# Transformer block with sliding-window and forgetting attention, feed-forward and pooling stages

A Trainium2 kernel in Tile, and a series of changes to it. Each change is traced through the code, then its result is given.

The kernel issues its instructions in program order under `tc.manual_schedule()`, while Tile supplies the semaphores and gives tiles their slots. Weights arrive as 1024-column pages on `nc.sync`, are split into a high and a low F32R part by the scalar engine and by the vector or GpSimd engine, and are multiplied as three products that accumulate in PSUM. Attention is a list of 32 `Swa` units followed by 32 `Fox` units, whose stages `s0` to `s3` run at the lags named in `LAGS`; between them `feed` advances projection generators called fillers. `Pending` holds sequences of deferred steps, and each tick runs one step of every sequence, so that splits and stores are issued a little after the matmuls they follow. Attention results, gates and row data pass through DRAM tiles such as `oa_dram`, `ob_dram`, `gate_dram` and `x2_dram` on the way to the later parts that load them.

## The inputs

The reference program's inputs, by name, type and shape:

~~~text
x: float32 [1, 1024, 1024]
p: float32 [1, 1, 1024, 256]
g_mix: float32 [1, 1024]
w_in: float32 [1, 1024, 4360]
b_forget: float32 [1, 8]
swa_sinks: float32 [1, 8]
w_br_swa: float32 [1, 512, 1024]
w_br_fox: float32 [1, 512, 1024]
w_mix_out: float32 [1, 1024, 1024]
g_mlp: float32 [1, 1024]
w_ff1: float32 [1, 1024, 4096]
w_ff2: float32 [1, 4096, 1024]
g_ple: float32 [1, 1024]
w_ple_gate: float32 [1, 1024, 1024]
w_ple_proj: float32 [1, 256, 1024]
g_final: float32 [1024]
norm_w_2: float32 [1, 1024]
pool_in_w_2: float32 [1, 1024, 2048]
pool_group_w_2: float32 [1, 4, 256, 256]
pool_group_b_2: float32 [1, 4, 256]
pool_scale_2: float32 [1, 1024]
pool_out_w_2: float32 [1, 1024, 1024]
gla_in_w_2: float32 [0, 1024, 3088]
gla_gk_w_2: float32 [0, 16, 512]
gla_gk_b_2: float32 [0, 512]
gla_head_norm_w_2: float32 [0, 256]
gla_out_w_2: float32 [0, 1024, 1024]
final_norm_w_2: float32 [1024]
~~~

## The kernel

This version passes the check below. Parts that the changes do not touch are left out, as marked.

~~~python
from contextlib import ExitStack
from itertools import chain
import numpy as np
import concourse.bass as bass
import concourse.tile as tile
from concourse import mybir
from concourse._compat import with_exitstack
F32 = mybir.dt.float32
F32R = mybir.dt.float32r
ACTF = mybir.ActivationFunctionType
ALU = mybir.AluOpType
P = 128
S = 1024
D = 1024
KT = D // P
NH = S // 512
HD = 64
HEADS = 8
DFF = 4096
CH = 4
NCHUNK = DFF // (CH * P)
EPS = 1e-6
BIG = 3.0e38
PAGES = 44
NT2 = 12
IN_ORDER = [("s", 2), ("s", 3)]
# ... lines 27 to 30 left out
class Pending:
    def __init__(self):
        self.seqs = []
    def defer(self, *steps):
        self.seqs.append(list(steps))
    def tick(self):
        for seq in list(self.seqs):
            seq.pop(0)()
            if not seq:
                self.seqs.remove(seq)
    def flush(self):
        while self.seqs:
            self.tick()
@with_exitstack
def block_kernel(ctx: ExitStack, tc: tile.TileContext, a: dict):
    nc = tc.nc
    pg = ctx.enter_context(tc.tile_pool(name="pg", bufs=PAGES))
    t2p = ctx.enter_context(tc.tile_pool(name="t2p", bufs=NT2))
    cst = ctx.enter_context(tc.tile_pool(name="cst", bufs=1))
    sm = ctx.enter_context(tc.tile_pool(name="sm", bufs=8))
    dmp = ctx.enter_context(tc.tile_pool(name="dmp", bufs=2))
    psp = ctx.enter_context(tc.tile_pool(name="psp", bufs=8, space=bass.MemoryType.PSUM))
    drm = ctx.enter_context(tc.tile_pool(name="drm", bufs=1, space=bass.MemoryType.DRAM))
    ctx.enter_context(tc.manual_schedule())
    uid = [0]
    def nop():
        pass
    def nm(s):
        uid[0] += 1
        return f"{s}_{uid[0]}"
    def page(dt=F32, name="pg"):
        return pg.tile([P, 1024], dt, tag="pg", name=nm(name))
    def half(dt=F32, name="t2"):
        return t2p.tile([P, 512], dt, tag="t2", name=nm(name))
    def bank(name="ps"):
        return psp.tile([P, 512], F32, tag="ps", name=nm(name))
    def small(n, name="sm"):
        return sm.tile([P, n], F32, tag=f"sm{n}", name=nm(name))
    def f32(ap):
        return ap.bitcast(F32)
    V, A, G, T = nc.vector, nc.scalar, nc.gpsimd, nc.tensor
    pend = Pending()
    defer, tick = pend.defer, pend.tick
    def mm(out, lhsT, rhs, start, stop):
        T.matmul(out, lhsT=lhsT, rhs=rhs, start=start, stop=stop)
    def load(out, in_):
        nc.sync.dma_start(out=out, in_=in_)
    def store(out, in_):
        defer(nop, nop, nop, lambda: nc.sync.dma_start(out=out, in_=in_))
    def const(name, shape):
        t = cst.tile(shape, F32, name=name)
        load(t, a[name])
        return t
    units = []
    def add_units(name, n):
        first = len(units)
        for i in range(n):
            units.append(a[name][i])
        return list(range(first, first + n))
    U_first = add_units("w_first", 4)
    U_in = add_units("w_in", 30)
    U_plep = add_units("w_plep", 2)
    U_bra = add_units("w_bra", 4)
    U_brb = add_units("w_brb", 4)
    U_mix = add_units("w_mix", 8)
    U_ff1, U_ff2 = [], []
    for c in range(NCHUNK):
        for i in range(CH):
            U_ff1.append(len(units))
            units.append(a["w_ff1"][c * CH + i])
        for i in range(CH):
            U_ff2.append(len(units))
            units.append(a["w_ff2"][c * CH + i])
    U_pleg = add_units("w_pleg", 8)
    U_pin, U_grp = [], []
    for i in range(16):
        U_pin.append(len(units))
        units.append(a["w_pin"][i])
        if i in (3, 11):
            U_grp.append(len(units))
            units.append(a["w_grp"][len(U_grp) - 1])
    U_pout = add_units("w_pout", 8)
    raw, hi_t, lo_t = {}, {}, {}
    ptr = {"dma": 0, "split": 0}
    pool_share = {"n": 0}
    fast = U_first + U_ff2[:CH] + U_pin[:3] + U_grp
    def w_dma(i):
        while ptr["dma"] <= min(i, len(units) - 1):
            j = ptr["dma"]
            raw[j] = page(F32, "wr")
            load(raw[j], units[j])
            ptr["dma"] += 1
    def w_lo(j):
        pool_share["n"] += 1
        eng = V if pool_share["n"] % 3 == 0 or j in fast else G
        eng.tensor_tensor(out=lo_t[j], in0=raw.pop(j), in1=f32(hi_t[j]), op=ALU.subtract)
    def w_split(j, now=False):
        hi_t[j] = page(F32R, "wh")
        lo_t[j] = page(F32R, "wl")
        def s_hi():
            A.copy(out=hi_t[j], in_=raw[j])
        def s_lo():
            w_lo(j)
        if now:
            s_hi()
            s_lo()
        else:
            defer(s_hi, s_lo)
    def w_ahead(split_to, dma_to, now=False):
        w_dma(max(dma_to, split_to))
        while ptr["split"] <= min(split_to, len(units) - 1):
            w_split(ptr["split"], now)
            ptr["split"] += 1
    def w_need(i):
        w_ahead(i, i, now=True)
        while i in raw:
            tick()
        return hi_t[i], lo_t[i]
    def w_drop(i):
        del hi_t[i], lo_t[i]
    mhalf = cst.tile([P, 1], F32, name="mhalf")
    G.memset(mhalf, -0.5)
    A.activation(out=small(1, "warm"), in_=mhalf, func=ACTF.Square)
    gmix = const("g_mix", [P, KT])
    xT, uh, ul = {}, {}, {}
    def prep_x(k):
        uh[k], ul[k] = page(F32R, "uh"), page(F32R, "ul")
        for c in ([slice(0, 512), slice(512, 1024)] if k == 0 else [slice(0, 1024)]):
            A.activation(out=uh[k][:, c], in_=xT[k][:, c], func=ACTF.Identity, scale=gmix[:, k:k + 1])
            V.scalar_tensor_tensor(out=ul[k][:, c], in0=xT[k][:, c], scalar=gmix[:, k:k + 1], in1=f32(uh[k][:, c]),
                                   op0=ALU.mult, op1=ALU.subtract)
    def sq_x(k):
        A.activation(out=xT[k], in_=xT[k], func=ACTF.Square)
        if k:
            V.tensor_tensor(out=xT[0], in0=xT[0], in1=xT[k], op=ALU.add)
            del xT[k]
    raw[0], xT[0] = page(F32, "wr"), page(F32, "xT")
    ptr["dma"] = 1
    for t, src in ((xT[0], a["xT"][0]), (raw[0], units[0])):
        load(t[:, 0:512], src[:, 0:512])
    load(xT[0][:, 512:1024], a["xT"][0][:, 512:1024])
    load(raw[0][:, 512:1024], units[0][:, 512:1024])
    for k in range(1, KT):
        if k % 2 == 0:
            w_dma(k // 2)
        xT[k] = page(F32, "xT")
        load(xT[k], a["xT"][k])
    ident = const("ident", [P, P])
    tri = const("tri", [P, P])
    ones = cst.tile([P, P], F32, name="ones")
    G.memset(ones, 1.0)
    wf_raw = half(F32, "wfr")
    load(wf_raw[:, 0:64], a["w_f"])
    wf = page(F32R, "wf")
    wfv = wf.rearrange("p (k c) -> p k c", k=KT)
    def prep_forget():
        G.memset(f32(wf), 0.0)
        rv = wf_raw[:, 0:64].rearrange("p (k c) -> p k c", k=KT)
        A.copy(out=wfv[:, :, 0:8], in_=rv)
        V.tensor_tensor(out=wfv[:, :, 8:16], in0=rv, in1=f32(wfv[:, :, 0:8]), op=ALU.subtract)
    bfor = const("b_forget", [P, HEADS])
    sink = const("sinks", [P, HEADS])
    cmask = const("cmask", [P, P])
    poolb = const("pool_b", [P, KT])
    pools = const("pool_s", [P, KT])
    rcnt = const("rcnt", [P, 64])
    def rsqrt_mean(ss, r=None):
        n = ss.shape[1]
        t = small(n, "rt")
        V.tensor_scalar(out=t, in0=ss, scalar1=1.0 / D, scalar2=EPS, op0=ALU.mult, op1=ALU.add)
        r = small(n, "rr") if r is None else r
        G.tensor_tensor(out=r, in0=t, in1=mhalf.to_broadcast([P, n]), op=ALU.pow)
        return r
    grp_ps = [[bank("g0") for _ in range(2)] for _ in range(3)]
    def first_cols(k, m):
        c = slice((k % 2) * 512 + m * P, (k % 2) * 512 + (m + 1) * P)
        return hi_t[k // 2][:, c], lo_t[k // 2][:, c]
    r_b = page(F32, "r_b")
    r1 = cst.tile([P, KT], F32, name="r1")
    def root_x():
        ps = bank("ss")
        for t in range(KT):
            mm(ps[:, t:t + 1], xT[0][:, t * P:(t + 1) * P], ones[:, 0:1], True, True)
        rsqrt_mean(ps[:, 0:KT], r1)
        xT.clear()
    def spread(r, dst, hf):
        ps = bank("rb")
        for j in range(4):
            t = hf * 4 + j
            T.matmul(ps[:, j * P:(j + 1) * P], lhsT=r[:, t:t + 1].to_broadcast([P, P]), rhs=ident, start=True, stop=True)
        V.tensor_copy(out=dst[:, hf * 512:(hf + 1) * 512], in_=ps)
# ... lines 222 to 250 left out
    def act_pairs(h):
        return [(uh[k][:, h * 512:(h + 1) * 512], ul[k][:, h * 512:(h + 1) * 512]) for k in range(KT)]
    def ws_half(ps, wts, acts):
        n = len(wts)
        for k in range(n):
            (wh, wl), (xh, xl) = wts[k], acts[k]
            mm(ps, wh, xh, k == 0, False)
            mm(ps, wh, xl, False, False)
            mm(ps, wl, xh, False, k == n - 1)
            yield 0.65
# ... lines 261 to 271 left out
    def drive(gen):
        for _ in gen:
            tick()
    def w_cols(u, nk=KT, c=P):
        hv = hi_t[u].rearrange("p (k c) -> p k c", k=nk)
        lv = lo_t[u].rearrange("p (k c) -> p k c", k=nk)
        return lambda m: [(hv[:, k, m * P:(m + 1) * P], lv[:, k, m * P:(m + 1) * P]) for k in range(nk)]
    def as_rows(ps, acts, wts):
        n = len(acts)
        for k in range(n):
# ... lines 282 to 288 left out
            yield 1.3
    def split_page(src, n=1, name="sp"):
        h, l = page(F32R, name + "h"), page(F32R, name + "l")
        A.copy(out=h, in_=src)
        V.tensor_tensor(out=l, in0=src, in1=f32(h), op=ALU.subtract)
        return h, l
    HS = [slice(0, 64), slice(64, 128)]
# ... lines 296 to 299 left out
        def s_hi():
            for hd in range(2):
                A.copy(out=tiles[hd][HS[hd], c], in_=t[HS[hd]])
        def s_lo():
            for hd in range(2):
                V.tensor_tensor(out=tiles[hd][HS[1 - hd], c], in0=t[HS[hd]],
                                in1=f32(tiles[hd][HS[hd], c]), op=ALU.subtract)
        return s_hi, s_lo
    def evac_q(ps, hf, tiles):
        defer(*evac_qk(ps, hf, -(HD ** -0.5), tiles))
    def evac_k(ps, hf, X, Y):
        s_hi, s_lo = evac_qk(ps, hf, 1.0, X)
        c = slice(hf * 512, (hf + 1) * 512)
        def s_swap():
            for hd in range(2):
                for i in range(2):
                    nc.sync.dma_start(out=f32(Y[hd][HS[i], c]), in_=f32(X[hd][HS[1 - i], c]))
        defer(s_hi, s_lo, s_swap)
    def evac_v(ps, hf):
        t = half(F32, "vT")
        c = slice(hf * 512, (hf + 1) * 512)
        V.tensor_tensor(out=t, in0=ps, in1=r_b[:, c], op=ALU.mult)
        return t
# ... lines 323 to 328 left out
        def s_hi():
            A.copy(out=dst[:, :, 0:HD], in_=src)
        def s_lo():
            V.tensor_tensor(out=dst[:, :, HD:P], in0=src, in1=f32(dst[:, :, 0:HD]), op=ALU.subtract)
# ... lines 333 to 339 left out
    def ev_first():
        for h in range(2):
            evac_k(grp_ps[0][h], h, swa["X"], swa["Y"])
        yield 0.0
        swaQ[0] = [page(F32R, "qS") for _ in range(2)]
        for h in range(2):
            evac_q(grp_ps[2][h], h, swaQ[0])
            yield 0.0
        for h in range(2):
            vts.append(evac_v(grp_ps[1][h], h))
            yield 0.0
        grp_ps.clear()
    done = set()
    c_dram = drm.tile([HEADS, S], F32, name="c_dram")
    oa_dram = drm.tile([4, P, 1024], F32, name="oa_dram")
    ob_dram = drm.tile([4, P, 1024], F32, name="ob_dram")
    def rest(n):
        for _ in range(n):
            yield 0.0
    def gen_forget():
# ... lines 360 to 375 left out
        yield 0.9
        two = half(F32, "f2")
        V.tensor_copy(out=two[:, 0:P], in_=ps[:, 0:P])
        tv = two[:, 0:P].rearrange("p (t c) -> p t c", t=KT)
        w = half(F32, "fw")
        y, e, s, s2, q, L = (w[:, i * 64:(i + 1) * 64] for i in range(6))
        V.tensor_tensor(out=y.rearrange("p (t c) -> p t c", t=KT), in0=tv[:, :, 0:8], in1=tv[:, :, 8:16], op=ALU.add)
        V.tensor_tensor(out=y.rearrange("p (t c) -> p t c", t=KT), in0=y.rearrange("p (t c) -> p t c", t=KT),
                        in1=bfor.unsqueeze(1).to_broadcast([P, KT, HEADS]), op=ALU.add)
        V.tensor_scalar(out=e, in0=y, scalar1=-1.0, scalar2=None, op0=ALU.mult)
        yield 0.0
        V.tensor_tensor(out=e, in0=e, in1=y, op=ALU.min)
        yield 0.0
        A.activation(out=e, in_=e, func=ACTF.Exp)
        yield 0.0
        V.tensor_scalar(out=s, in0=e, scalar1=2.0, scalar2=None, op0=ALU.add)
        yield 0.0
        V.reciprocal(out=s, in_=s)
        yield 0.0
        V.tensor_tensor(out=s, in0=s, in1=e, op=ALU.mult)
        yield 0.0
        V.tensor_tensor(out=s2, in0=s, in1=s, op=ALU.mult)
        yield 0.0
        V.tensor_scalar(out=q, in0=s2, scalar1=2.0 / 19.0, scalar2=None, op0=ALU.mult)
        yield 0.0
        for i in range(8, 0, -1):
            V.scalar_tensor_tensor(out=q, in0=q, scalar=2.0 / (2 * i + 1), in1=s2, op0=ALU.add, op1=ALU.mult)
            yield 0.0
        V.scalar_tensor_tensor(out=q, in0=q, scalar=2.0, in1=s, op0=ALU.add, op1=ALU.mult)
        yield 0.0
        V.scalar_tensor_tensor(out=L, in0=y, scalar=0.0, in1=q, op0=ALU.min, op1=ALU.subtract)
        yield 0.0
        yield from rest(8)
        ps = bank("cs")
        T.matmul(ps[:, 0:64], lhsT=tri, rhs=L, start=True, stop=False)
        for t in range(KT - 1):
            n = KT - 1 - t
            T.matmul(ps[:, (t + 1) * 8:64].rearrange("p (n h) -> p n h", n=n), lhsT=ones,
                     rhs=L[:, t * 8:(t + 1) * 8].unsqueeze(1).to_broadcast([P, n, HEADS]), start=False, stop=t == KT - 2)
        cc = half(F32, "cc")[:, 0:64]
        V.tensor_copy(out=cc.rearrange("p (h t) -> p h t", h=HEADS), in_=ps[:, 0:64].rearrange("p (t h) -> p h t", h=HEADS))
        yield from rest(4)
        ps = bank("ct")
        T.transpose(ps[0:64, 0:P], cc, ident)
        ct = half(F32, "ct")
        V.tensor_copy(out=ct[0:64, 0:P], in_=ps[0:64, 0:P])
        nc.sync.dma_start(out=c_dram.rearrange("h (t s) -> (h t) s", t=KT), in_=ct[0:64, 0:P])
        yield 0.1
    def gen_proj(u, evac):
        i = None if u is None else U_in[IN_ORDER.index(u)]
        if i is not None:
            w_need(i)
            w_ahead(i, i + 2)
            wts = w_cols(i)(0)
        else:
            wts = [first_cols(k, 3) for k in range(KT)]
            w_ahead(U_in[0], U_in[0] + 1)
        for hf in range(2):
            ps = bank("pj")
            for n, c in enumerate(ws_half(ps, wts, act_pairs(hf))):
                if n == 4 and i is not None and (hf == 0 or i == U_in[-1]):
                    w_ahead(i + 1 + hf, i + 2 + hf)
                yield c
            evac(ps, hf)
        if i is not None:
            w_drop(i)
        else:
            for j in U_first:
                w_drop(j)
    pair = {}
    def gen_pair(p):
# ... lines 447 to 449 left out
        def ev_v(ps, hf):
            vt[hf] = evac_v(ps, hf)
        yield from gen_proj(("v", p), ev_v)
        d["Q"] = [page(F32R, "qF") for _ in range(2)]
        n = 0
        for c in gen_proj(("q", p), lambda ps, hf: evac_q(ps, hf, d["Q"])):
            yield c
            n += 1
            if n in (2, 4):
                v_turn(vt[n // 2 - 1], d["V"][n // 2 - 1])
                yield 0.45
        d["X"] = [page(F32R, "kX") for _ in range(2)]
        d["Y"] = [page(F32R, "kY") for _ in range(2)]
        yield from gen_proj(("k", p), lambda ps, hf: evac_k(ps, hf, d["X"], d["Y"]))
    def gen_q(t):
        swaQ[t] = [page(F32R, "qS") for _ in range(2)]
        yield from gen_proj(("s", t) if t > 1 else None, lambda ps, hf: evac_q(ps, hf, swaQ[t]))
    def gen_start():
        side = chain(ev_first(), gen_forget())
        for c in chain(gen_q(1), gen_q(2), gen_q(3), gen_gate(0), gen_gate(1)):
            yield c
            yield next(side, 0.0)
        yield from side
    gate_dram = drm.tile([16, P, S], F32, name="gate_dram")
    def gen_gate(n):
        t = page(F32, "gate")
        def ev(ps, hf):
            c = slice(hf * 512, (hf + 1) * 512)
            V.tensor_tensor(out=t[:, c], in0=ps, in1=r_b[:, c], op=ALU.mult)
            if hf:
                store(gate_dram[n], t)
        yield from gen_proj(("g", n), ev)
    pp_dram = drm.tile([KT, P, D], F32, name="pp_dram")
    pT = []
    def gen_pT(split):
        for k in range(2):
            if split:
                pT[k] = split_page(pT[k], name="pT")
            else:
                pT.append(page(F32, "pT"))
                load(pT[k], a["pT"][k])
            yield 0.0
    oas = {}
    oar = {}
    def fetch_oa(i):
        oar[i] = page(F32, "oar")
        load(oar[i], oa_dram[i])
    def split_oa(i):
        u, hf = divmod(i, 2)
        oas[hf, u] = split_page(oar.pop(i), name="oa")
    def gen_ple():
        acts = pT
        for i in U_plep:
            w_need(i)
        w_ahead(U_plep[-1], U_bra[1])
        wts = [(hi_t[i], lo_t[i]) for i in U_plep]
        for t in range(KT):
            c = slice(t * P, (t + 1) * P)
            if t < 4:
                fetch_oa(t)
            ps = [bank("pp") for _ in range(2)]
            yield from as_rows(ps, [(h_[:, c], l_[:, c]) for h_, l_ in acts], wts)
            o = page(F32, "pp")
            A.copy(out=o[:, 0:512], in_=ps[0])
            V.tensor_copy(out=o[:, 512:1024], in_=ps[1])
            store(pp_dram[t], o)
            if 2 <= t < 6:
                split_oa(t - 2)
            if t >= 2:
                w_ahead(min(U_bra[0] + (t - 2) // 2, U_bra[2]), min(U_bra[1] + (t - 2) // 2, U_bra[3]))
        for i in U_plep:
            w_drop(i)
    negT = [page(F32, "negT") for _ in range(2)]
    swab = half(F32, "swab")
    load(swab[:, 0:256], a["swa_tab"])
    for h in range(HEADS):
        G.tensor_scalar(out=negT[h // 4][:, (h % 4) * 256:(h % 4 + 1) * 256], in0=swab[:, 0:256],
                        scalar1=2.0 ** (-8.0 * (h + 1) / HEADS), scalar2=None, op0=ALU.mult)
    oa = {}
    class Swa:
        LAGS = (0, 1, 3, 5)
        def __init__(self, u, g, n):
            self.u, self.g, self.n = u, g, n
            self.need = "start" if u else None
            self.cost = [0.45, 0.0, 0.45, 0.45]
        def s0(self):
            u, g, n = self.u, self.g, self.n
            base = max(n - 1, 0) * P
            w = 256 if n else P
            ps = bank("s")
            self.S = half(F32, "S")
            self.nm, self.z = small(2, "nm"), small(4, "z")
            for i in range(2):
                q = swaQ[2 * u + i][g][:, n * P:(n + 1) * P]
                o = ps[:, i * 256:(i + 1) * 256]
                mm(o, q, swa["X"][g][:, base:base + 256], True, False)
                mm(o, q, swa["Y"][g][:, base:base + 256], False, True)
            yield 0.45
            for i in range(2):
# ... lines 549 to 558 left out
            A.activation(out=self.z[:, 2:4], in_=self.z[:, 2:4], func=ACTF.Exp)
        def s1(self):
            w = 256 if self.n else P
            V.tensor_tensor(out=self.z[:, 0:2], in0=self.z[:, 0:2], in1=self.z[:, 2:4], op=ALU.add)
            V.reciprocal(out=self.z[:, 0:2], in_=self.z[:, 0:2])
            sv = self.S.rearrange("p (i s) -> p i s", i=2)[:, :, 0:w]
            G.tensor_tensor(out=sv, in0=sv, in1=self.z[:, 0:2].unsqueeze(2).to_broadcast([P, 2, w]), op=ALU.mult)
            yield 0.0
        def s2(self):
            nk = 2 if self.n else 1
            ps = bank("t")
# ... lines 570 to 578 left out
        def s3(self):
            u, g, n = self.u, self.g, self.n
            nk = 2 if n else 1
            base = max(n - 1, 0)
            ps = bank("o")
            for kt in range(nk):
                j = base + kt
                v = swa["V"][j // 4].rearrange("p (t h c) -> p t h c", t=4, h=2)[:, j % 4, g]
                mm(ps[:, 0:256], v, self.ph[:, kt * 256:(kt + 1) * 256], kt == 0, False)
                mm(ps[:, 0:256], v, self.pl[:, kt * 256:(kt + 1) * 256], False, kt == nk - 1)
            yield 0.45
            if (u, n // 4) not in oa:
                oa[u, n // 4] = page(F32, "oa")
            t = half(F32, "ot")
            A.copy(out=t[0:64, 0:256], in_=ps[64:128, 0:256])
            dst = oa[u, n // 4].rearrange("p (t s) -> p t s", t=2)[HS[g], :, (n % 4) * P:(n % 4 + 1) * P]
            V.tensor_tensor(out=dst, in0=ps[0:64, 0:256].rearrange("p (t s) -> p t s", t=2),
                            in1=t[0:64, 0:256].rearrange("p (t s) -> p t s", t=2), op=ALU.add)
            if (u, n, g) == (1, 6, 0):
                fetch_c(0, 0)
            if n % 4 == 3 and g == 1:
                o = oa.pop((u, n // 4))
                store(oa_dram[u * 2 + n // 4], o)
    ob, cb = {}, {}
    def fetch_c(p, hd):
        if (p, hd) not in cb:
            cb[p, hd] = page(F32, "cb")
            load(cb[p, hd], c_dram[2 * p + hd:2 * p + hd + 1].to_broadcast([P, S]))
    class Fox:
        LAGS = (0, 1, 2, 3)
        def __init__(self, p, hd, Gq):
            self.p, self.hd, self.G = p, hd, Gq
            self.need = ("k", p)
            self.L = [256 * Gq + P, 256 * Gq + 2 * P]
            w = sum(sum(self.chunks(n)) for n in self.L) * 0.43 / 512
            self.cost = [w, 0.0, 0.109 * (4 * Gq + 3), 0.43 * (Gq + 1)]
        @staticmethod
        def chunks(n):
            if n <= 512:
                return [max(n, 256)]
            return [n - 256, 256] if n < 768 else [512, n - 512]
        def s0(self):
            p, hd, Gq = self.p, self.hd, self.G
            fetch_c(p, hd)
            if Gq == 2 and p * 2 + hd < 7:
                fetch_c(*divmod(p * 2 + hd + 1, 2))
            B = cb[p, hd]
# ... lines 626 to 632 left out
            for i in range(2):
                n, L = 2 * Gq + i, self.L[i]
                D_ = dmp.tile([P, P], F32, tag="dm", name=nm("dm"))
# ... lines 636 to 654 left out
                A.activation(out=St[:, 0:L], in_=St[:, 0:L], func=ACTF.Exp, bias=last, scale=-1.0,
                             accum_out=self.z[:, i:i + 1])
        def s1(self):
            V.reciprocal(out=self.z, in_=self.z)
            for i, L in enumerate(self.L):
# ... lines 660 to 665 left out
            yield 0.0
        def s2(self):
            nk = 2 * self.G + 2
            self.ph, self.pl = [], []
# ... lines 670 to 687 left out
        def s3(self):
            p, hd, Gq = self.p, self.hd, self.G
            nk = 2 * Gq + 2
            ps = bank("o")
            for j in range(nk):
                v = pair[p]["V"][j // 4].rearrange("p (t h c) -> p t h c", t=4, h=2)[:, j % 4, hd]
                c = slice((j % 4) * 256, (j % 4 + 1) * 256)
                mm(ps[:, 0:256], v, self.ph[j // 4][:, c], j == 0, False)
                mm(ps[:, 0:256], v, self.pl[j // 4][:, c], False, j == nk - 1)
                yield 0.215
            if p not in ob:
                ob[p] = page(F32, "ob")
            t = half(F32, "ot")
            A.copy(out=t[0:64, 0:256], in_=ps[64:128, 0:256])
            V.tensor_tensor(out=ob[p][HS[hd], Gq * 256:(Gq + 1) * 256], in0=ps[0:64, 0:256], in1=t[0:64, 0:256],
                            op=ALU.add)
            if hd == 1 and Gq == (0 if p == 3 else 3):
                src = ob.pop(p).rearrange("p (g i c) -> p g i c", i=2, c=P)
                dst = ob_dram[p].rearrange("p (g i c) -> p g i c", i=2, c=P)
                for i in range(2):
                    store(dst[:, :, i], src[:, :, 1 - i])
    attn_units = [Swa(u, g, n) for u in range(2) for n in range(KT) for g in range(2)]
    attn_units += [Fox(p, hd, Gq if (p, hd) != (3, 1) else 3 - Gq) for p in range(4) for hd in range(2) for Gq in range(4)]
    fillers = [("start", gen_start, 60.3)]
    for kind, n in IN_ORDER:
        if kind == "g" and n > 1:
            fillers.append((("g", n), lambda n=n: gen_gate(n), 10.4))
            if n in (12, 14):
                fillers.append((("pT", n), lambda n=n: gen_pT(n == 14), 0.0))
        elif kind == "k":
            fillers.append((("k", n), lambda n=n: gen_pair(n), 32.1))
    fillers.append(("ple", gen_ple, 20.8))
    fstate = {"cum": 0.0, "i": 0, "gen": None}
    def fill_step():
        if fstate["i"] >= len(fillers):
            return False
        if fstate["gen"] is None:
            fstate["gen"] = fillers[fstate["i"]][1]()
        try:
            fstate["cum"] += next(fstate["gen"])
            tick()
        except StopIteration:
            key = fillers[fstate["i"]][0]
            defer(nop, nop, nop, lambda: done.add(key))
            fstate["gen"] = None
            fstate["i"] += 1
        return True
    def fill_until(key):
        while key not in done:
            assert fill_step()
        pend.flush()
    LEAD, TAIL = 18.5, 12.0
    total_fill = sum(f[2] for f in fillers)
    total_attn = sum(sum(x.cost) for x in attn_units)
    def feed(x):
        while fstate["cum"] < LEAD + (total_fill - LEAD - TAIL) * x / total_attn:
            if not fill_step():
                break
    nsink = cst.tile([P, HEADS], F32, name="nsink")
    V.tensor_scalar(out=nsink, in0=sink, scalar1=-1.0, scalar2=None, op0=ALU.mult)
    feed(0.0)
    pend.flush()
    acum = 0.0
    N = len(attn_units)
    for step in range(N + 3):
        for st, lag in ((3, 5), (3, 3), (2, 3), (2, 2), (1, 1), (0, 0)):
            i = step - lag
            if not 0 <= i < N:
                continue
            x = attn_units[i]
            if lag != x.LAGS[st]:
                continue
            if st == 0 and x.need is not None and x.need not in done:
                fill_until(x.need)
            for c in getattr(x, f"s{st}")():
                acum += c
                tick()
                feed(acum)
                if step >= N - 1:
                    fill_step()
    while fstate["i"] < len(fillers):
        fill_step()
    uh.clear()
    ul.clear()
    def split_halves(src, dst, i):
        for hf in range(2):
            if (hf, i // 2) not in dst:
                dst[hf, i // 2] = (page(F32R, "bh"), page(F32R, "bl"))
            h_, l_ = (x[:, (i % 2) * 512:(i % 2 + 1) * 512] for x in dst[hf, i // 2])
            c = slice(hf * 512, (hf + 1) * 512)
            A.copy(out=h_, in_=src[:, c])
            V.tensor_tensor(out=l_, in0=src[:, c], in1=f32(h_), op=ALU.subtract)
    def inner_acts(d, hf):
        return [tuple(x[:, (i % 2) * 512:(i % 2 + 1) * 512] for x in d[hf, i // 2]) for i in range(4)]
    gt = {}
    def load_gate(n):
        if n < 16:
            gt[n] = page(F32, "gate")
            load(gt[n], gate_dram[n])
            A.activation(out=gt[n], in_=gt[n], func=ACTF.Sigmoid)
# ... lines 788 to 811 left out
    def load_half(j):
        if j < 16:
            hf, m = divmod(j, KT)
            gh_[j] = half(F32, "gth")
            load(gh_[j], gate_dram[2 * m + 1][:, hf * 512:(hf + 1) * 512])
            A.activation(out=gh_[j], in_=gh_[j], func=ACTF.Sigmoid)
    load_half(0)
    load_half(1)
    for hf in range(2):
        for m in range(KT):
# ... lines 822 to 835 left out
            def links(m=m, hf=hf, g=g):
                h_, l_ = (x[:, (m % 2) * 512:(m % 2 + 1) * 512] for x in mix[hf, m // 2])
                y = ya[hf, m // 2][:, (m % 2) * 512:(m % 2 + 1) * 512]
                def s0():
                    V.tensor_tensor(out=g, in0=g, in1=y, op=ALU.add)
                    if m % 2:
                        del ya[hf, m // 2]
                def s1():
                    A.copy(out=h_, in_=g)
                def s2():
                    V.tensor_tensor(out=l_, in0=g, in1=f32(h_), op=ALU.subtract)
                return s0, s1, s2
# ... lines 848 to 852 left out
    def half_acts(d, t):
        out = []
        for k in range(KT):
            h_, l_ = d[t // 4, k // 2]
            c = slice((k % 2) * 512 + (t % 4) * P, (k % 2) * 512 + (t % 4 + 1) * P)
            out.append((h_[:, c], l_[:, c]))
        return out
    def mov_acts(d, hf):
        out = []
        for k in range(KT):
            h_, l_ = d[hf, k // 2]
            c = slice((k % 2) * 512, (k % 2 + 1) * 512)
            out.append((h_[:, c], l_[:, c]))
        return out
    def bcast_row(name):
        t = page(F32, name)
        load(t, a[name].to_broadcast([P, D]))
        return t
    def turn(u, t, dst, rows=False):
        hf = t // 4
        if rows:
            dst[t] = (page(F32R, "th"), page(F32R, "tl"))
        for kq in range(2):
            ps = bank("tr")
            for kk in range(4):
                T.transpose(ps[:, kk * P:(kk + 1) * P], u[kq][:, kk * P:(kk + 1) * P], ident)
            if rows:
                h_, l_ = (x[:, kq * 512:(kq + 1) * 512] for x in dst[t])
                A.copy(out=h_, in_=ps)
                V.tensor_tensor(out=l_, in0=ps, in1=f32(h_), op=ALU.subtract)
                continue
            for kp in range(2):
                key = (hf, kq * 2 + kp)
                if key not in dst:
                    dst[key] = (page(F32R, "th"), page(F32R, "tl"))
            pieces = []
            for kp in range(2):
                h_, l_ = (x.rearrange("p (k s) -> p k s", k=2)[:, :, (t % 4) * P:(t % 4 + 1) * P]
                          for x in dst[hf, kq * 2 + kp])
                src = ps[:, kp * 256:(kp + 1) * 256].rearrange("p (k s) -> p k s", k=2)
                A.copy(out=h_, in_=src)
                pieces.append((h_, l_, src))
            for h_, l_, src in pieces:
                V.tensor_tensor(out=l_, in0=src, in1=f32(h_), op=ALU.subtract)
    def row_acts(d, t):
        return [tuple(x[:, k * P:(k + 1) * P] for x in d[t]) for k in range(KT)]
    H = {}
    gml = bcast_row("g_mlp")
    def stat(src, ss):
        for q in range(2):
            j = half(F32, "sq")
            A.activation(out=j, in_=src[:, q * 512:(q + 1) * 512], func=ACTF.Square, accum_out=ss[:, q:q + 1])
    def add_halves(out, ss):
        v = ss.rearrange("p (t h) -> p t h", h=2)
        V.tensor_tensor(out=out.unsqueeze(2), in0=v[:, :, 0:1], in1=v[:, :, 1:2], op=ALU.add)
    def rsqrt_halves(ss, r):
        add_halves(r, ss)
        rsqrt_mean(r, r)
    class Turns:
        def __init__(self, dst, gain, rows=False):
            self.dst, self.gain, self.rows, self.next, self.u = dst, gain, rows, 0, None
        def make(self, upto):
            t = self.next
            if self.u is None and t < min(upto, KT):
                self.u = [half(F32, "u") for _ in range(2)]
                for q in range(2):
                    c = slice(q * 512, (q + 1) * 512)
                    V.tensor_tensor(out=self.u[q], in0=H[t][:, c], in1=self.gain[:, c], op=ALU.mult)
        def turn(self):
            if self.u is not None:
                turn(self.u, self.next, self.dst, self.rows)
                self.u = None
                self.next += 1
        def upto(self, t):
            while self.next < t:
                self.make(t)
                self.turn()
    def row_pairs(acts, wts):
        ps = [[bank("rp") for _ in range(2)] for _ in range(2)]
        def run():
            for k, (wh, wl) in enumerate(wts):
                for i in range(2):
# ... lines 935 to 958 left out
    ss2, r2 = cst.tile([P, 2 * KT], F32, name="ss2"), cst.tile([P, KT], F32, name="r2")
    def load_x(t):
        if t < KT:
            H[t] = page(F32, "h")
            load(H[t], a["x"][t])
# ... lines 964 to 990 left out
    def root2():
        add_halves(r2, ss2)
        V.tensor_scalar(out=r2, in0=r2, scalar1=1.0 / D, scalar2=EPS, op0=ALU.mult, op1=ALU.add)
        V.reciprocal(out=r2, in_=r2)
    u3 = {}
    ss3 = cst.tile([P, 2 * KT], F32, name="ss3")
    r3 = cst.tile([P, KT], F32, name="r3")
    def ev_ff(ps, fh, fl, c):
        r = half(F32, "re")
        A.activation(out=r, in_=ps, func=ACTF.Relu)
        f = half(F32, "ff")
        def s0():
            V.scalar_tensor_tensor(out=f, in0=ps, scalar=0.0, in1=r, op0=ALU.max, op1=ALU.mult)
        def s1():
            A.copy(out=fh[:, c], in_=f)
        def s2():
            V.tensor_tensor(out=fl[:, c], in0=f, in1=f32(fh[:, c]), op=ALU.subtract)
        defer(s0, s1, s2)
    for c in range(NCHUNK):
        F = [(page(F32R, "fh"), page(F32R, "fl")) for _ in range(CH)]
# ... lines 1011 to 1077 left out
        F = None
# ... lines 1079 to 1083 left out
    x2_dram = drm.tile([KT, P, D], F32, name="x2_dram")
    u4 = {}
    ssf, ss4 = (cst.tile([P, 2 * KT], F32, name=x) for x in ("ssf", "ss4"))
    rf, r4 = (cst.tile([P, KT], F32, name=x) for x in ("rf", "r4"))
# ... lines 1088 to 1092 left out
    def load_pp(t):
        if t < KT:
            pp[t] = page(F32, "ppr")
            load(pp[t], pp_dram[t])
    def embed(t, ps):
        sg = [half(F32, "sg") for _ in range(2)]
        for f in range(2):
            c = slice(f * 512, (f + 1) * 512)
            A.activation(out=sg[f], in_=ps[f], func=ACTF.Sigmoid, scale=r3[:, t:t + 1])
            V.tensor_tensor(out=sg[f], in0=sg[f], in1=pp[t][:, c], op=ALU.mult)
            V.tensor_tensor(out=H[t][:, c], in0=sg[f], in1=H[t][:, c], op=ALU.add)
        del pp[t]
    def after(t):
        st = {}
        def s0():
            stat(H[t], ssf[:, 2 * t:2 * t + 2])
        def s1():
            rsqrt_halves(ssf[:, 2 * t:2 * t + 2], rf[:, t:t + 1])
        def s2():
            st["x"] = page(F32, "x2")
            if t < KT - 1:
                G.tensor_tensor(out=st["x"], in0=H[t], in1=rf[:, t:t + 1].to_broadcast([P, D]), op=ALU.mult)
                G.tensor_tensor(out=st["x"], in0=st["x"], in1=gf, op=ALU.mult)
            else:
                V.scalar_tensor_tensor(out=st["x"], in0=H[t], scalar=rf[:, t:t + 1], in1=gf, op0=ALU.mult, op1=ALU.mult)
        def s3():
            nc.sync.dma_start(out=x2_dram[t], in_=st["x"])
            stat(st["x"], ss4[:, 2 * t:2 * t + 2])
            st.clear()
        def s4():
            rsqrt_halves(ss4[:, 2 * t:2 * t + 2], r4[:, t:t + 1])
        def s5():
            G.tensor_tensor(out=r4[:, t:t + 1], in0=r4[:, t:t + 1], in1=rf[:, t:t + 1], op=ALU.mult)
        if t < KT - 1:
            return s0, nop, s1, nop, s2, nop, nop, nop, nop, s3, nop, nop, s4, nop, s5
        return s0, nop, nop, s1, nop, nop, nop, s2, nop, nop, nop, s3, nop, nop, s4, nop, nop, s5
    r_b4 = page(F32, "r_b4")
    pend.flush()
    rsqrt_halves(ss3, r3)
    load_pp(0)
    load_pp(1)
    turns3.upto(2)
    n = 0
    for t, ps in row_tiles(lambda t: row_acts(u3, t), wg):
        if ps is None:
            n += 1
            tick()
            if t >= 5 and n == 5:
                w_ahead(U_pin[t - 5], U_pin[t - 5] + 1)
            if n in ((2, 8) if t == 0 else (1,)):
                turns3.make(KT)
# ... lines 1144 to 1160 left out
    Y = {}
    def pooled(ps, g):
        U = page(F32, "U")
# ... lines 1164 to 1169 left out
        def dbl():
            s, w = st["s"], st["w"]
            n = page(F32, "win")
            V.tensor_tensor(out=n[:, w:S], in0=s[:, w:S], in1=s[:, 0:S - w], op=ALU.add)
            V.tensor_copy(out=n[:, 0:w], in_=s[:, 0:w])
            st["s"], st["w"] = n, 2 * w
        def mean():
            s = st["s"]
            o = page(F32, "po")
            V.scalar_tensor_tensor(out=o, in0=s, scalar=1.0 / win, in1=U, op0=ALU.mult, op1=ALU.subtract)
            V.tensor_tensor(out=s[:, 0:win], in0=s[:, 0:win], in1=rcnt[:, g * 16:g * 16 + win], op=ALU.mult)
            V.tensor_tensor(out=o[:, 0:win], in0=s[:, 0:win], in1=U[:, 0:win], op=ALU.subtract)
            st["o"] = o
        def s_hi():
            A.copy(out=h_, in_=st["o"])
        def s_lo():
            V.tensor_tensor(out=l_, in0=st["o"], in1=f32(h_), op=ALU.subtract)
            st.clear()
        defer(*([dbl] * (g + 1)), mean, s_hi, s_lo)
        return h_, l_
    def silu_gate(ps, m):
        o = page(F32, "sl")
        for h in range(2):
            c = slice(h * 512, (h + 1) * 512)
            s = half(F32, "sgm")
            V.tensor_tensor(out=o[:, c], in0=ps[h], in1=r_b4[:, c], op=ALU.mult)
            A.activation(out=s, in_=o[:, c], func=ACTF.Sigmoid)
            V.scalar_tensor_tensor(out=o[:, c], in0=o[:, c], scalar=pools[:, m:m + 1], in1=s,
                                   op0=ALU.mult, op1=ALU.mult)
        return o
    for g in range(4):
# ... lines 1201 to 1246 left out
        for hf in range(2):
            for d in range(2):
# ... lines 1249 to 1256 left out
                V.scalar_tensor_tensor(out=y, in0=ps, scalar=poolb[:, m:m + 1], in1=res[2 + d][:, c],
                                       op0=ALU.add, op1=ALU.mult)
                def s1(m=m, c=c, y=y):
                    A.copy(out=Y[m][0][:, c], in_=y)
                def s2(m=m, c=c, y=y):
                    V.tensor_tensor(out=Y[m][1][:, c], in0=y, in1=f32(Y[m][0][:, c]), op=ALU.subtract)
                defer(s1, s2)
# ... lines 1264 to 1269 left out
    def load_x2(t):
        if t < KT:
            H[t] = page(F32, "x2r")
            load(H[t], x2_dram[t])
    rl, ssl = cst.tile([P, KT], F32, name="rl"), cst.tile([P, 2 * KT], F32, name="ssl")
    fw = bcast_row("final_norm_w_2")
    def add_res(t, f, ps):
        c = slice(f * 512, (f + 1) * 512)
        V.tensor_tensor(out=H[t][:, c], in0=ps, in1=H[t][:, c], op=ALU.add)
    def finish(t):
        def s1():
            rsqrt_halves(ssl[:, 2 * t:2 * t + 2], rl[:, t:t + 1])
        def s2():
            V.scalar_tensor_tensor(out=H[t], in0=H[t], scalar=rl[:, t:t + 1], in1=fw, op0=ALU.mult, op1=ALU.mult)
            nc.sync.dma_start(out=a["out"][t], in_=H.pop(t))
        return lambda: stat(H[t], ssl[:, 2 * t:2 * t + 2]), s1, s2
    def y_acts(t):
        return [(Y[m][0][:, t * P:(t + 1) * P], Y[m][1][:, t * P:(t + 1) * P]) for m in range(KT)]
# ... lines 1288 to 1323 left out
def _tiles(w, nk):
    c = 1024 // nk
    K, N = w.shape
    return np.ascontiguousarray(w.reshape(nk, P, N // c, c).transpose(2, 1, 0, 3)).reshape(N // c, P, 1024)
# ... lines 1328 to 1383 left out
_NAMES = ["x", "p", "g_mix", "w_in", "b_forget", "swa_sinks", "w_br_swa", "w_br_fox", "w_mix_out", "g_mlp",
          "w_ff1", "w_ff2", "g_ple", "w_ple_gate", "w_ple_proj", "g_final", "norm_w_2", "pool_in_w_2",
          "pool_group_w_2", "pool_group_b_2", "pool_scale_2", "pool_out_w_2", "final_norm_w_2"]
def kernel(**inputs):
# ... lines 1388 to 1393 left out
    for name, v in laid.items():
        v = np.ascontiguousarray(v)
        arrays[f"in_{name}_dram"] = v
        aps[name] = nc.dram_tensor(f"in_{name}_dram", v.shape, F32, kind="ExternalInput").ap()
    aps["out"] = nc.dram_tensor("out_0_dram", (KT, P, D), F32, kind="ExternalOutput").ap()
# ... lines 1399 to 1403 left out
~~~

## The check

Each version is built for the chip and then run in the instruction-level simulator with its race detector on. The run must end, and the outputs must be finite and agree with the reference within bounds. A version can fail by a data race (a PSUM bank conflict among them), a semaphore race, a deadlock, NaN or inf, wrong values, a read of memory that it has not written, or a refusal by the build. The simulator fills memory that was never written with NaN and refuses most reads of bytes that still belong to an earlier tile. Tile gives a tile its slot at its first write; tiles of one tag take their slots in the order in which the code first writes them, while other ready work may be reordered; a deadlock over slots is found when the kernel is built.

## Change 1, to the kernel above

~~~diff
--- before.py
+++ after.py
@@ -75,8 +75,6 @@
         T.matmul(out, lhsT=lhsT, rhs=rhs, start=start, stop=stop)
     def load(out, in_):
         nc.sync.dma_start(out=out, in_=in_)
-    def store(out, in_):
-        defer(nop, nop, nop, lambda: nc.sync.dma_start(out=out, in_=in_))
     def const(name, shape):
         t = cst.tile(shape, F32, name=name)
         load(t, a[name])
@@ -113,7 +111,6 @@
     raw, hi_t, lo_t = {}, {}, {}
     ptr = {"dma": 0, "split": 0}
     pool_share = {"n": 0}
-    fast = U_first + U_ff2[:CH] + U_pin[:3] + U_grp
     def w_dma(i):
         while ptr["dma"] <= min(i, len(units) - 1):
             j = ptr["dma"]
@@ -122,7 +119,7 @@
             ptr["dma"] += 1
     def w_lo(j):
         pool_share["n"] += 1
-        eng = V if pool_share["n"] % 3 == 0 or j in fast else G
+        eng = V if j < 4 or pool_share["n"] % 3 == 0 or U_pin[0] <= j <= U_pin[2] else G
         eng.tensor_tensor(out=lo_t[j], in0=raw.pop(j), in1=f32(hi_t[j]), op=ALU.subtract)
     def w_split(j, now=False):
         hi_t[j] = page(F32R, "wh")
@@ -466,7 +463,7 @@
         yield from gen_proj(("s", t) if t > 1 else None, lambda ps, hf: evac_q(ps, hf, swaQ[t]))
     def gen_start():
         side = chain(ev_first(), gen_forget())
-        for c in chain(gen_q(1), gen_q(2), gen_q(3), gen_gate(0), gen_gate(1)):
+        for c in chain(gen_q(1), gen_q(2), gen_q(3), gen_gate(0)):
             yield c
             yield next(side, 0.0)
         yield from side
@@ -477,7 +474,7 @@
             c = slice(hf * 512, (hf + 1) * 512)
             V.tensor_tensor(out=t[:, c], in0=ps, in1=r_b[:, c], op=ALU.mult)
             if hf:
-                store(gate_dram[n], t)
+                nc.sync.dma_start(out=gate_dram[n], in_=t)
         yield from gen_proj(("g", n), ev)
     pp_dram = drm.tile([KT, P, D], F32, name="pp_dram")
     pT = []
@@ -512,7 +509,7 @@
             o = page(F32, "pp")
             A.copy(out=o[:, 0:512], in_=ps[0])
             V.tensor_copy(out=o[:, 512:1024], in_=ps[1])
-            store(pp_dram[t], o)
+            nc.sync.dma_start(out=pp_dram[t], in_=o)
             if 2 <= t < 6:
                 split_oa(t - 2)
             if t >= 2:
@@ -598,7 +595,7 @@
                 fetch_c(0, 0)
             if n % 4 == 3 and g == 1:
                 o = oa.pop((u, n // 4))
-                store(oa_dram[u * 2 + n // 4], o)
+                defer(nop, lambda: nc.sync.dma_start(out=oa_dram[u * 2 + n // 4], in_=o))
     ob, cb = {}, {}
     def fetch_c(p, hd):
         if (p, hd) not in cb:
@@ -704,13 +701,15 @@
             if hd == 1 and Gq == (0 if p == 3 else 3):
                 src = ob.pop(p).rearrange("p (g i c) -> p g i c", i=2, c=P)
                 dst = ob_dram[p].rearrange("p (g i c) -> p g i c", i=2, c=P)
-                for i in range(2):
-                    store(dst[:, :, i], src[:, :, 1 - i])
+                def spill():
+                    for i in range(2):
+                        nc.sync.dma_start(out=dst[:, :, i], in_=src[:, :, 1 - i])
+                defer(nop, spill)
     attn_units = [Swa(u, g, n) for u in range(2) for n in range(KT) for g in range(2)]
     attn_units += [Fox(p, hd, Gq if (p, hd) != (3, 1) else 3 - Gq) for p in range(4) for hd in range(2) for Gq in range(4)]
-    fillers = [("start", gen_start, 60.3)]
+    fillers = [("start", gen_start, 49.9)]
     for kind, n in IN_ORDER:
-        if kind == "g" and n > 1:
+        if kind == "g" and n:
             fillers.append((("g", n), lambda n=n: gen_gate(n), 10.4))
             if n in (12, 14):
                 fillers.append((("pT", n), lambda n=n: gen_pT(n == 14), 0.0))
@@ -885,14 +884,9 @@
                 key = (hf, kq * 2 + kp)
                 if key not in dst:
                     dst[key] = (page(F32R, "th"), page(F32R, "tl"))
-            pieces = []
-            for kp in range(2):
-                h_, l_ = (x.rearrange("p (k s) -> p k s", k=2)[:, :, (t % 4) * P:(t % 4 + 1) * P]
-                          for x in dst[hf, kq * 2 + kp])
+                h_, l_ = (x.rearrange("p (k s) -> p k s", k=2)[:, :, (t % 4) * P:(t % 4 + 1) * P] for x in dst[key])
                 src = ps[:, kp * 256:(kp + 1) * 256].rearrange("p (k s) -> p k s", k=2)
                 A.copy(out=h_, in_=src)
-                pieces.append((h_, l_, src))
-            for h_, l_, src in pieces:
                 V.tensor_tensor(out=l_, in0=src, in1=f32(h_), op=ALU.subtract)
     def row_acts(d, t):
         return [tuple(x[:, k * P:(k + 1) * P] for x in d[t]) for k in range(KT)]
@@ -1115,16 +1109,16 @@
                 G.tensor_tensor(out=st["x"], in0=st["x"], in1=gf, op=ALU.mult)
             else:
                 V.scalar_tensor_tensor(out=st["x"], in0=H[t], scalar=rf[:, t:t + 1], in1=gf, op0=ALU.mult, op1=ALU.mult)
+            nc.sync.dma_start(out=x2_dram[t], in_=st["x"])
         def s3():
-            nc.sync.dma_start(out=x2_dram[t], in_=st["x"])
             stat(st["x"], ss4[:, 2 * t:2 * t + 2])
             st.clear()
         def s4():
             rsqrt_halves(ss4[:, 2 * t:2 * t + 2], r4[:, t:t + 1])
         def s5():
-            G.tensor_tensor(out=r4[:, t:t + 1], in0=r4[:, t:t + 1], in1=rf[:, t:t + 1], op=ALU.mult)
+            V.tensor_tensor(out=r4[:, t:t + 1], in0=r4[:, t:t + 1], in1=rf[:, t:t + 1], op=ALU.mult)
         if t < KT - 1:
-            return s0, nop, s1, nop, s2, nop, nop, nop, nop, s3, nop, nop, s4, nop, s5
+            return s0, s1, nop, s2, nop, nop, nop, nop, s3, nop, s4, nop, s5
         return s0, nop, nop, s1, nop, nop, nop, s2, nop, nop, nop, s3, nop, nop, s4, nop, nop, s5
     r_b4 = page(F32, "r_b4")
     pend.flush()
~~~

This change issues several stores sooner, reassigns engines for some weight splits and `s5`, makes gate 1 its own filler, and reorders `turn` and `after`. Two things are to be checked: whether every store on the `nc.sync` queue follows its tile's writes without holding back loads those writes need, and whether `gen_start` without `gen_gate(1)` still finishes `gen_forget` and keeps the units of `U_in` in order.

The gate store is issued when `hf` is 1, after the vector engine has written both halves of `t`; the `pp` store follows its `A.copy` and `V.tensor_copy`; the `x2_dram` store follows the multiplies in `s2`. The `oa` and `ob` stores go out two ticks after the addition that completes their page, and each lambda or `spill` holds the page from its own `s3` frame. Every wait of such a store points to an instruction issued earlier, whose loads stand earlier on `nc.sync`. A load behind the store is therefore never one that the store waits for.

`gen_start` now pairs 4 × 16 = 64 main steps with side steps, and these run `gen_forget` to its end before the "start" key is deferred. Gate 0 stays there. The test `kind == "g" and n` adds gate 1 and later gates as the loop walks `IN_ORDER`, the list that indexes `U_in`, and `w_need` splits all lower units first.

`w_lo` on either engine reads SBUF pages only, and Tile orders the matmuls after it.

Verdict: it passes the check.

Result: the version passed the check.

## Change 2, on top of change 1

~~~diff
--- before.py
+++ after.py
@@ -402,15 +402,21 @@
         yield 0.0
         V.scalar_tensor_tensor(out=L, in0=y, scalar=0.0, in1=q, op0=ALU.min, op1=ALU.subtract)
         yield 0.0
-        yield from rest(8)
+        yield from rest(3)
         ps = bank("cs")
-        T.matmul(ps[:, 0:64], lhsT=tri, rhs=L, start=True, stop=False)
-        for t in range(KT - 1):
-            n = KT - 1 - t
-            T.matmul(ps[:, (t + 1) * 8:64].rearrange("p (n h) -> p n h", n=n), lhsT=ones,
-                     rhs=L[:, t * 8:(t + 1) * 8].unsqueeze(1).to_broadcast([P, n, HEADS]), start=False, stop=t == KT - 2)
-        cc = half(F32, "cc")[:, 0:64]
-        V.tensor_copy(out=cc.rearrange("p (h t) -> p h t", h=HEADS), in_=ps[:, 0:64].rearrange("p (t h) -> p h t", h=HEADS))
+        T.matmul(ps[:, 0:64], lhsT=tri, rhs=L, start=True, stop=True)
+        T.matmul(ps[:, 64:128], lhsT=ones, rhs=L, start=True, stop=True)
+        tot = half(F32, "tot")
+        V.tensor_copy(out=tot[:, 0:128], in_=ps[:, 0:128])
+        run = tot[:, 128:192]
+        V.memset(run[:, 0:8], 0.0)
+        for t in range(1, KT):
+            V.tensor_tensor(out=run[:, t * 8:(t + 1) * 8], in0=run[:, (t - 1) * 8:t * 8],
+                            in1=tot[:, 64 + (t - 1) * 8:64 + t * 8], op=ALU.add)
+        cc = tot[:, 192:256]
+        V.tensor_tensor(out=cc.rearrange("p (h t) -> p h t", h=HEADS),
+                        in0=tot[:, 0:64].rearrange("p (t h) -> p h t", h=HEADS),
+                        in1=run.rearrange("p (t h) -> p h t", h=HEADS), op=ALU.add)
         yield from rest(4)
         ps = bank("ct")
         T.transpose(ps[0:64, 0:P], cc, ident)
@@ -430,8 +436,8 @@
         for hf in range(2):
             ps = bank("pj")
             for n, c in enumerate(ws_half(ps, wts, act_pairs(hf))):
-                if n == 4 and i is not None and (hf == 0 or i == U_in[-1]):
-                    w_ahead(i + 1 + hf, i + 2 + hf)
+                if hf == 0 and n == 4 and i is not None:
+                    w_ahead(i + 1, i + 2)
                 yield c
             evac(ps, hf)
         if i is not None:
~~~

This change computes the forget prefix sums from two matmuls and a vector running sum in `tot`, shortens a rest, and drops a late `w_ahead` call in `gen_proj`. Two things are to be checked: whether both `start=True` matmuls into one `cs` bank leave complete results for the copy to `tot`, and whether `U_plep[1]` is loaded and split before `gen_ple` multiplies by it.

The first matmul writes `ps[:, 0:64]` and the second `ps[:, 64:128]`, each with `start=True, stop=True`. The PSUM page of the Trainium skill states that such a start clears the written bits of the whole bank, not its data. The second start therefore leaves columns 0 to 63 as stored, and no later matmul accumulates into them before `V.tensor_copy` reads 128 complete columns. In `tot`, `run` takes columns 128 to 191: eight are set to zero, and seven additions fill the rest with the totals of earlier blocks. `cc` takes 192 to 255 as local prefix plus `run`, the same sum as eight accumulated matmuls.

`U_in` is units 4 to 33 and `U_plep` is 34 and 35. In the projection with `i` = 33, `w_ahead(i, i + 2)` has loaded 35, and `w_ahead(i + 1, i + 2)` defers the split of 34. `gen_ple` begins with `w_need(i)` for both: ticks finish 34, and `now=True` runs `s_hi` and `s_lo` of 35 at once. Only then is `wts` built, so the matmuls follow both splits.

Verdict: it passes the check.

Result: the version passed the check.

## Change 3, to the kernel above

~~~diff
--- before.py
+++ after.py
@@ -527,7 +527,7 @@
                         scalar1=2.0 ** (-8.0 * (h + 1) / HEADS), scalar2=None, op0=ALU.mult)
     oa = {}
     class Swa:
-        LAGS = (0, 1, 3, 5)
+        LAGS = (0, 1, 3, 6)
         def __init__(self, u, g, n):
             self.u, self.g, self.n = u, g, n
             self.need = "start" if u else None
@@ -750,7 +750,7 @@
     acum = 0.0
     N = len(attn_units)
     for step in range(N + 3):
-        for st, lag in ((3, 5), (3, 3), (2, 3), (2, 2), (1, 1), (0, 0)):
+        for st, lag in ((3, 6), (3, 4), (2, 3), (2, 2), (1, 1), (0, 0)):
             i = step - lag
             if not 0 <= i < N:
                 continue
~~~

This change sets the last entry of `Swa.LAGS` to 6 and replaces the pairs `(3, 5)` and `(3, 3)` in the step loop by `(3, 6)` and `(3, 4)`. Two things are to be checked: whether the `t2` slots suffice while `ph` and `pl` of `Swa` live until lag 6, and whether the loop's pairs cover every stage and lag in `Swa.LAGS` and `Fox.LAGS`.

At step k, `s3` of unit k-6 comes before `s2` of k-3 and `s0` of k. Three `S` tiles and three pairs of `ph` and `pl` make nine `t2` tiles of twelve, and `ot` or `two` with what `gen_forget` or `gen_pair` holds across a yield adds at most three. The slots suffice, and `Swa.s3` fills and stores all four blocks of `oa_dram`.

`Fox.LAGS` is `(0, 1, 2, 3)`. The pairs for stage 3 are now (3, 6) and (3, 4). For a `Fox` unit `lag != x.LAGS[st]` compares 6 and then 4 with 3, and both times the loop continues. `s0`, `s1` and `s2` run through (0, 0), (1, 1) and (2, 2), but `s3` is called for none of the 32 units.

The page `ob[p]` is created in `s3`, filled there by `V.tensor_tensor`, and stored there by two DMAs for each of four `p`. None of those eight stores is issued. `ob_dram` keeps the NaN of memory never written, and the forgetting branch's result, which passes through it, is NaN.

Verdict: it produces NaN or inf.

Result: the version produced NaN or inf.

~~~text
NonfiniteError: ob_dram_386 has 131072 nan elements, 100%
~~~
